# A change to a kernel

A Trainium2 kernel in Tile for eight cores. Each change is traced through the code before it is run; then its result is given, and at the end why.

## The inputs

From the reference program:

~~~python
D_MODEL = 1024
BATCH = 1
SEQ = 1024
DEPTH = 2
D_MIX = 1024
W_GRP = D_MIX // 4
HEAD_DIM = 64
N_HEADS = W_GRP // HEAD_DIM
NSA_DK = 64
CMP_STRIDE = 16
CMP_BLOCK = 2 * CMP_STRIDE
CMP_HIDDEN = 128
SEL_BLOCK = 64
N_SEL = 16
WINDOW = 512
Q_BLOCK = 128
REL_BUCKETS = 32
REL_MAX_EXACT = REL_BUCKETS // 2
REL_MAX_DIST = 128
SGU_CHUNK = 128
CONV_WIDTH = 31
RWKV_LORA = 32
RWKV_GN_EPS = 64e-5
RWKV_SHIFT_W = 3 * W_GRP + 2 * RWKV_LORA
PLE_DIM = 256
NORM_EPS = 1e-6
NEG = -1e30
FORCE = 1e4
PROJ_WIDTHS = [
    W_GRP, NSA_DK, NSA_DK, NSA_DK, NSA_DK, NSA_DK, NSA_DK, 3 * N_HEADS, W_GRP,
    W_GRP, W_GRP, W_GRP,
    W_GRP, W_GRP, W_GRP,
    RWKV_SHIFT_W, W_GRP,
]
N_IN = sum(PROJ_WIDTHS)
kernel_name = "hybrid_nsa_gmlp_conformer_rwkv7_block"
_drawn_inputs = setup_float32
def setup_float32(seed: int = 0) -> dict:
    key = jax.random.key(0)
    ks = iter(jax.random.split(key, 40))
    nrm = lambda shape, s=1.0: s * jax.random.normal(next(ks), shape, jnp.float32)
    D, L, C, H = DEPTH, RWKV_LORA, W_GRP, N_HEADS
    return {
        "x": nrm((BATCH, SEQ, D_MODEL)),
        "p": nrm((DEPTH, BATCH, SEQ, PLE_DIM)),
        "rel_bias": nrm((REL_BUCKETS, N_HEADS), 0.5),
        "w_in": nrm((D, D_MODEL, N_IN), D_MODEL ** -0.5),
        "w_out": nrm((D, D_MIX, D_MODEL), D_MIX ** -0.5),
        "g_pre": 1.0 + nrm((D, D_MODEL), 0.05),
        "g_post": 1.0 + nrm((D, D_MODEL), 0.05),
        "nsa_pos": nrm((D, 2, CMP_BLOCK, NSA_DK), 0.1),
        "nsa_w1": nrm((D, 2, CMP_BLOCK * NSA_DK, CMP_HIDDEN), (CMP_BLOCK * NSA_DK) ** -0.5),
        "nsa_w2": nrm((D, 2, CMP_HIDDEN, NSA_DK), CMP_HIDDEN ** -0.5),
        "sgu_ln_g": 1.0 + nrm((D, C), 0.05),
        "sgu_ln_b": nrm((D, C), 0.02),
        "sgu_w": nrm((D, H, SGU_CHUNK, SGU_CHUNK), SGU_CHUNK ** -0.5),
        "sgu_b": 1.0 + nrm((D, H, SGU_CHUNK), 0.05),
        "conv_w": nrm((D, CONV_WIDTH, C), CONV_WIDTH ** -0.5),
        "conv_b": nrm((D, C), 0.02),
        "conv_ln_g": 1.0 + nrm((D, C), 0.05),
        "conv_ln_b": nrm((D, C), 0.02),
        "conv_pw": nrm((D, C, C), C ** -0.5),
        "conv_pw_b": nrm((D, C), 0.02),
        "rwkv_mu": jax.random.uniform(next(ks), (D, RWKV_SHIFT_W), jnp.float32),
        "rwkv_w0": -2.0 + nrm((D, C), 1.0),
        "rwkv_w_up": nrm((D, L, C), 0.5 * L ** -0.5),
        "rwkv_a0": nrm((D, C), 0.1),
        "rwkv_a_up": nrm((D, L, C), 0.5 * L ** -0.5),
        "rwkv_k_k": 0.85 + nrm((D, C), 0.05),
        "rwkv_k_a": 1.0 + nrm((D, C), 0.05),
        "rwkv_r_k": nrm((D, H, HEAD_DIM), 0.1),
        "rwkv_gn_g": 1.0 + nrm((D, C), 0.05),
        "rwkv_gn_b": nrm((D, C), 0.02),
        "ple_proj": nrm((D, PLE_DIM, D_MODEL), PLE_DIM ** -0.5),
        "ple_gate": nrm((D, D_MODEL, D_MODEL), D_MODEL ** -0.5),
    }
def setup_float32(seed=0):
    import zlib
    import numpy as np
    out = dict(_drawn_inputs(seed))
    spreads = {}
    factors = {'nsa_pos': 3.336,
     'sgu_ln_g': 3.616,
     'sgu_ln_b': 8.0,
     'conv_b': 3.284,
     'conv_ln_b': 6.59,
     'conv_pw_b': 4.051,
     'rwkv_k_k': 3.085,
     'rwkv_gn_b': 4.047}
    for name, (base, spread) in spreads.items():
        noise = np.random.default_rng([zlib.crc32(name.encode()), seed]).standard_normal(out[name].shape)
        drawn = base * np.exp(spread * noise) if base else spread * noise
        out[name] = __import__('jax').numpy.asarray(drawn.astype(out[name].dtype))
    for name, factor in factors.items():
        out[name] = (out[name] * factor).astype(out[name].dtype)
    return out
def setup_inputs():
    return {k: jnp.asarray(v).astype(jnp.bfloat16) for k, v in setup_float32(0).items()}
~~~

## The kernel

This version passes the check below. Parts that the changes do not touch are left out, as marked.

~~~python
import math
import numpy as np
import ml_dtypes
import concourse.bass as bass
import concourse.tile as tile
from concourse import mybir
from concourse.kernels.custom_comms.mesh import tile_mesh_allgather_device
F32 = mybir.dt.float32
BF = mybir.dt.bfloat16
ACT = mybir.ActivationFunctionType
ALU = mybir.AluOpType
AX = mybir.AxisListType
GROUPS = [list(range(8))]
NEG = -1e30
NC = 8
SHIFT = 1040
VL = 2176
E05 = math.exp(-0.5)
GC = math.sqrt(2.0 / math.pi)
def input_shard_spec():
    a = ("core_a", "core_b", "hbm")
    return {"x": (None, a, None), "p": (None, None, a, None)}
def _bucket(n):
    n = np.maximum(n, 0)
    nf = np.maximum(n, 16).astype(np.float32)
    large = 16 + (np.log(nf / np.float32(16)) / np.float32(math.log(8.0)) * np.float32(16)).astype(np.int32)
    large = np.minimum(large, 31)
    return np.where(n < 16, n, large)
def _consts():
    i = np.arange(128)
    s, t = i[:, None], i[None, :]
    ident = (s == t).astype(np.float32)
    anti = (s + t == 127).astype(np.float32)
    m_lt = (s < t).astype(np.float32)
    m_le = (s <= t).astype(np.float32)
    levels = []
    for b in (1, 2, 4, 8, 16, 32, 64):
        levels.append(((s // (2 * b) == t // (2 * b)) & (s % (2 * b) >= b) & (t % (2 * b) < b)).astype(np.float32))
    e = np.arange(VL)
    d = e - SHIFT
    oh = np.zeros((33, VL), np.float32)
    oh[32] = d < 0
    oh[_bucket(d), e] += d >= 0
    wmask = (s >= t).astype(np.float32) * NEG
    shm = (s == t - 1).astype(np.float32) - ident
    mid = (s <= 63).astype(np.float32) * np.ones((128, 128), np.float32)
    c_ex = m_lt - mid
    c_in = m_le - mid
    c_su = (s > t).astype(np.float32)
    w2 = np.stack([(i <= 63), np.ones(128)], 1).astype(np.float32)
    return ident, anti, m_lt, m_le, levels, oh, wmask, shm, c_ex, c_in, c_su, w2
def kernel(tc, ins, outs):
    nc = tc.nc
    bfnp = ml_dtypes.bfloat16
    ident_n, anti_n, m_lt_n, m_le_n, lev_n, oh_n, wmask_n, shm_n, c_ex_n, c_in_n, c_su_n, w2_n = _consts()
    out = outs[0]
    pid = nc.partition_id()
    cb = np.concatenate([m_lt_n, m_le_n, m_lt_n, m_le_n, lev_n[0].T] + lev_n + [wmask_n], 1)
    cba_d = nc.inline_tensor(np.concatenate([ident_n, anti_n, shm_n], 1).astype(bfnp), name="cba")
    cb_d = nc.inline_tensor(cb.astype(bfnp), name="cb")
    cf = np.concatenate([c_ex_n, c_in_n, c_su_n, w2_n], 1)
    cf_d = nc.inline_tensor(cf.astype(np.float32), name="cf")
    oh_d = nc.inline_tensor(oh_n.astype(bfnp), name="oh")
    aug_n = np.zeros((10, 8, 128), np.float32)
    for c in range(8):
        aug_n[c, :] = (7 - np.arange(8) > c)[:, None]
    aug_n[8, 0:6] = 1
    aug_n[9] = NEG
    aug_d = nc.inline_tensor(aug_n.reshape(10, 1024).astype(bfnp), name="aug")
    vec_d = nc.dram_tensor("vec_d", [4, VL], BF)
    from contextlib import ExitStack
    with ExitStack() as es:
        cp = es.enter_context(tc.tile_pool(name="cp", bufs=1))
        wp = es.enter_context(tc.tile_pool(name="wp", bufs=1))
        sp = es.enter_context(tc.tile_pool(name="sp", bufs=1))
        pr_ = es.enter_context(tc.tile_pool(name="pr", bufs=3, space=bass.MemoryType.PSUM))
        pa_ = es.enter_context(tc.tile_pool(name="pa", bufs=1, space=bass.MemoryType.PSUM))
        po = es.enter_context(tc.tile_pool(name="po", bufs=1, space=bass.MemoryType.PSUM))
        pb_ = es.enter_context(tc.tile_pool(name="pb", bufs=1, space=bass.MemoryType.PSUM))
        pw_ = es.enter_context(tc.tile_pool(name="pw", bufs=1, space=bass.MemoryType.PSUM))
        def mr_(shape=(128, 512), dt=F32, name="mr"):
            return alloc(pr_, shape, dt, "r", name, 3)
        aflip = [0]
        def mm(shape=(128, 512), dt=F32, name="mm"):
            aflip[0] ^= 1
            return (ma if aflip[0] else mc)(shape, dt, name)
        def ma(shape=(128, 512), dt=F32, name="mm"):
            return alloc(pa_, shape, dt, "a", name, 1)
        def mc(shape=(128, 512), dt=F32, name="mm"):
            return alloc(pa_, shape, dt, "c", name, 1)
        def mo(shape=(128, 512), dt=F32, name="mo"):
            return alloc(po, shape, dt, "po", name, 1)
        wb = [0]
        def mw(shape=(128, 512), dt=F32, name="mw"):
            wb[0] = 1
            return alloc(pw_, shape, dt, "w", name, 1)
        def mb(shape=(128, 512), dt=F32, name="mb"):
            return alloc(pb_, shape, dt, "b", name, 1)
        ALIAS = {"x1": "every2", "xin": "mix", "tz": "NMQ", "rk": "sq", "DT": "sq", "x1T": "hT", "ysq": "sq", "bon": "lw", "every0": "every2", "mT": "hd", "hal": "kk0", "tc_": "cvt0", "pph": "TT", "zs": "TT", "zm": "NMQ", "swT": "sw", "pT_": "ycT", "k1": "Kt"}
        def t_(shape, dt, name):
            return alloc(sp, shape, dt, ALIAS.get(name, name), name, 1)
        HOP = {"PE": 0.18, "DVE": 0.13, "ACT": 0.13, "POOL": 0.13, "SP": 1.0, "CC": 0.3}
        free = {"PE": 0.0, "DVE": 0.0, "ACT": 0.0, "POOL": 0.0, "SP": 0.0}
        wr, rd = {}, {}
        slots = {}
        dmaq = [0.0]
        outst = []
        lastpool = [None]
        def alloc(pool, shape, dt, tag, name, bufs):
            t = pool.tile(list(shape), dt, tag=tag, name=name) if bufs == 1 else pool.tile(list(shape), dt, tag=tag, bufs=bufs, name=name)
            key = t[:].name
            hist = slots.setdefault(tag, [])
            if len(hist) >= bufs:
                old = hist[-bufs]
                e = max(wr.get(old, (0.0, ""))[0], rd.get(old, 0.0)) + 0.15
                wr[key] = (e, "")
            hist.append(key)
            return t
        def is_ap(x):
            return hasattr(x, "space") and hasattr(x, "name") and hasattr(x, "free_size")
        class Op:
            def __init__(self, eng, name, fn, a, k, pin=True):
                self.t0 = None
                self.eng, self.opname, self.fn, self.a, self.k, self.pin = eng, name, fn, a, k, pin
                aps = [x for x in list(a) + [v for n, v in k.items() if n not in ("accum_out", "out")] if is_ap(x)]
                outs_ = [k[n] for n in ("out", "accum_out") if n in k and is_ap(k[n])]
                if "out" not in k and aps:
                    outs_.append(aps[0])
                    aps = aps[1:]
                self.w, self.r = outs_, aps
                self.wn = [x.name for x in outs_]
                self.rn = [x.name for x in aps]
                self.dur = self.cost()
            def as_(self, t, suffix):
                self.wn = [n + suffix if n == t[:].name else n for n in self.wn]
                return self
            def cost(self):
                if self.eng == "SP":
                    return 0.38
                o = self.w[0] if self.w else None
                e = o.free_size() if o is not None else 0
                if self.eng == "PE":
                    c = e * 0.00052
                    if self.r and self.r[0].dtype == F32:
                        c *= 4
                    return max(c, 0.03)
                ps = any(x.space == bass.MemoryType.PSUM for x in self.w + self.r)
                f4 = ps or any(x.dtype == F32 and x.free_size() > 8 for x in self.w + self.r)
                n_in = max([e] + [x.free_size() for x in self.r])
                if self.eng == "DVE":
                    if self.opname in ("tensor_reduce", "bn_stats", "scalar_tensor_tensor"):
                        return 0.07 + n_in * 0.00105
                    return 0.07 + n_in * (0.00105 if f4 else 0.00052)
                if self.eng == "ACT":
                    return 0.05 + n_in * 0.00085
                if ALU.pow in self.a:
                    return 0.55 if e < 4 else 1.0
                return 0.05 + n_in * (0.0023 if self.opname != "memset" else 0.0005)
            def ready(self):
                t = 0.0
                for n in self.rn:
                    if n in wr:
                        e, g = wr[n]
                        t = max(t, e + (0.0 if g == self.eng else HOP.get(g, 0.0)))
                for n in self.wn:
                    if n in wr:
                        e, g = wr[n]
                        if g != "SP" or self.eng != "SP":
                            t = max(t, e if g == self.eng else e + (0.1 if g else 0.0))
                    if n in rd:
                        t = max(t, rd[n] + 0.1 if self.eng != "PE" else rd[n])
                return t
            def start(self):
                return max(free[self.eng], self.ready())
            def commit(self, s):
                e = s + self.dur
                free[self.eng] = e
                for n in self.rn:
                    rd[n] = max(rd.get(n, 0.0), e)
                if self.eng == "SP":
                    o = self.a[0] if self.a else self.k["out"]
                    src = self.a[1] if len(self.a) > 1 else self.k["in_"]
                    nb = 2.0
                    for d in o.shape:
                        nb *= d
                    inner = src.shape[-1] * 2
                    dur = max(nb / 330e3 * (2.0 if inner <= 256 else 1.0), 0.05)
                    b = max(dmaq[0], s + 1.2)
                    dmaq[0] = b + dur; print("MDL", self.wn, round(s,2), round(b,2), round(b+dur,2))
                    outst.append(b + dur)
                    if len(outst) >= 8:
                        free["SP"] = max(free["SP"], outst[-8])
                    for n in self.wn:
                        wr[n] = (b + dur, "SP")
                    for n in self.rn:
                        rd[n] = max(rd.get(n, 0.0), b + dur)
                    return
                for n in self.wn:
                    wr[n] = (max(e, wr.get(n, (0, ""))[0]), self.eng)
            def emit(self):
                r = self.fn(*self.a, **self.k)
                if self.pin:
                    tc.keep_in_program_order(r)
                if self.eng == "POOL":
                    lastpool[0] = r.ins
        class Gather(Op):
            def __init__(self, out_, in_, stream=None):
                self.t0 = None
                self.eng, self.o, self.i, self.stream = "POOL", out_, in_, stream
                self.wn, self.rn = [out_.name], [in_.name]
                self.dur = 0.1
            def commit(self, s):
                free["POOL"] = s + 0.1
                rd[self.i.name] = max(rd.get(self.i.name, 0.0), s + 1.0)
                nb = 2.0
                for d in self.o.shape:
                    nb *= d
                b = max(dmaq[0], s + 0.6)
                dmaq[0] = b + nb / 360e3
                wr[self.o.name] = (dmaq[0] + 1.3, "CC")
            def emit(self):
                with tc.issue_after(lastpool[0]):
                    tile_mesh_allgather_device(tc, self.o, self.i, "R p f -> S p R f", replica_groups=GROUPS, stream=self.stream)
        def gather(o, i, stream=None):
            return Gather(o, i, stream)
        class need:
            def __init__(self, L, f):
                self.L, self.f = L, f
        class Pin:
            def __init__(self, eng, name):
                self._e, self._n = eng, name
            def __getattr__(self, n):
                f = getattr(self._e, n)
                return lambda *a, **k: Op(self._n, n, f, a, k)
        V, S, G, T, Q = Pin(nc.vector, "DVE"), Pin(nc.scalar, "ACT"), Pin(nc.gpsimd, "POOL"), Pin(nc.tensor, "PE"), Pin(nc.sync, "SP")
        dma = Q.dma_start
        def rsqrt(out_, in_, n):
            yield G.tensor_tensor(out_, in_, mhalf[:, 0:n], ALU.pow)
        x_sb = sp.tile([128, 1024], F32, name="x_sb")
        xin = t_([128, 1024], BF, "xin")
        CB = cp.tile([128, cb.shape[1]], BF, name="CB")
        CBa = cp.tile([128, 384], BF, name="CBa")
        smalls = [cp.tile([74, 128], BF, name=f"small{i}") for i in range(2)]
        IDb = CBa[:, 0:128]
        ANTI = CBa[:, 128:256]
        M_LT, M_LE = CB[:, 0:128], CB[:, 128:256]
        LEV = [CB[:, 640 + 128 * j: 768 + 128 * j] for j in range(7)]
        LEVT = [CB[:, 512:640]]
        rb = cp.tile([33, 4], BF, name="rb")
        ones = cp.tile([128, 128], BF, name="ones")
        mhalf = cp.tile([128, 8], F32, name="mhalf")
        every1 = cp.tile([128, 16, 514], BF, name="every1")
        Sall = cp.tile([128, 8, 2, 64], BF, name="Sall")
        cat = cp.tile([65, 128], BF, name="cat")
        pay = cp.tile([128, 514], BF, name="pay")
        pay2 = cp.tile([128, 384], BF, name="pay2")
        S0 = cp.tile([128, 2, 128], BF, name="S0")
        hid = cp.tile([128, 2, 64], BF, name="hid")
        vc = cp.tile([64, 65], BF, name="vc")
        kcT = cp.tile([97, 64], BF, name="kcT")
        qS = cp.tile([97, 4, 128], BF, name="qS")
        qW = cp.tile([97, 4, 128], BF, name="qW")
        wkS = cp.tile([97, 8, 128], BF, name="wkS")
        wkW = cp.tile([97, 5, 128], BF, name="wkW")
        zE = cp.tile([128, 7, 128], BF, name="zE")
        everyZ = cp.tile([128, 9, 7], BF, name="everyZ")
        zl = cp.tile([128, 7], BF, name="zl")
        halfid = cp.tile([128, 128], BF, name="halfid")
        SM = [cp.tile([128, 74], F32, name=f"sm{i}") for i in range(2)]
        SMB = [cp.tile([128, 74], BF, name=f"smb{i}") for i in range(2)]
        CF = cp.tile([128, cf.shape[1]], F32, name="CF")
        C_EX, C_IN, C_SU, W2 = CF[:, 0:128], CF[:, 128:256], CF[:, 256:384], CF[:, 384:386]
        WMK = CB[:, 1536:1664]
        SHM = CBa[:, 256:384]
        hkR = cp.tile([128, 4, 2, 128], BF, name="hkR")
        hkc_ = cp.tile([64, 4, 128], BF, name="hkc")
        oh_s = wp.tile([33, VL], BF, tag="Wg", name="oh_s")
        vec_s = wp.tile([4, VL], BF, tag="Wp", name="vec_s")
        ROWSA = [("rwkv_k_k", 256), ("rwkv_mu", 832), ("rwkv_k_a", 256)]
        ROWSB = [("rwkv_r_k", 256), ("rwkv_gn_g", 256), ("rwkv_gn_b", 256), ("sgu_ln_g", 256), ("sgu_ln_b", 256),
                 ("conv_ln_g", 256), ("conv_ln_b", 256), ("g_post", 1024)]
        PIECES = (("WR", 0, 2444, 3276), ("WA", 0, 0, 908), ("Wo", 512, 3276, 3532), ("Wo", 0, 1676, 2188),
# ... lines 283 to 285 left out
        LY = [Layer(), Layer()]
# ... lines 287 to 290 left out
        def walloc(L, i, t):
            w = {"WR": 832, "WA": 908, "Wo": 1024, "Wg": 1024}[t]
            if t == "WR":
                big = alloc(wp, [128, 6656], BF, "WR", f"WR{i}", 1)
                L.wt[t] = big[:, 0:8 * 832].rearrange("p (k c) -> p k c", k=8)
            else:
                L.wt[t] = alloc(wp, [128, 8, w], BF, t, f"{t}w{i}", 1)[:]
        def loadw(i, n, step=1):
            L = LY[i]
            t, o, a, b = PIECES[n]
            wsrc = ins["w_in"][i].rearrange("(k p) n -> p k n", p=128)
            for k0 in range(0, 8, step):
                yield dma(L.wt[t][:, k0:k0 + step, o:o + b - a], wsrc[:, k0:k0 + step, a:b])
        def loadrows(i, spec, tag):
            L = LY[i]
            tot = sum(w for _, w in spec)
            rows = alloc(wp, [128, tot], BF, tag, f"{tag}{i}", 1)
            c0 = 0
            for nm, w in spec:
                L.P[nm] = rows[:, c0:c0 + w]
                c0 += w
                a = ins[nm][i]
                src = a.rearrange("a b -> (a b)") if len(a.shape) == 2 else a
                yield dma(L.P[nm], src.unsqueeze(0).to_broadcast([128, src.shape[0]]))
        def load_lora(i):
            lo = alloc(wp, [65, 512], BF, "lora", f"lora{i}", 1)
            yield G.memset(lo[:], 0.0)
            yield dma(lo[0:32, 0:256], ins["rwkv_w_up"][i, :, :])
            yield dma(lo[32:64, 256:512], ins["rwkv_a_up"][i, :, :])
            yield dma(lo[64:65, 0:256], ins["rwkv_w0"][i, :].unsqueeze(0))
            yield dma(lo[64:65, 256:512], ins["rwkv_a0"][i, :].unsqueeze(0))
            LY[i].lo = lo
        def load_w1(i):
            L = LY[i]
            L.w1 = alloc(wp, [128, 32, 128], BF, "w1", f"w1_{i}", 1)
            for a in range(2):
                for q in range(0, 32, 8):
                    yield dma(L.w1[64 * a:64 * a + 64, q:q + 8, :], ins["nsa_w1"][i, a].rearrange("(q d) n -> d q n", d=64)[:, q:q + 8, :])
            L.w2t = cp.tile([128, 2, 64], BF, name=f"w2_{i}")
            yield dma(L.w2t[:], ins["nsa_w2"][i].rearrange("a p d -> p a d"))
            L.pos = t_([64, 64], BF, "pos")
            yield dma(L.pos[:], ins["nsa_pos"][i].rearrange("a q d -> (a q) d"))
        def load_misc(i):
            L = LY[i]
# ... lines 335 to 347 left out
        def load_out(i, which):
            L = LY[i]
            tag, nm = (("Wo", "w_out"), ("Wg", "ple_gate"))[which]
            t = alloc(wp, [128, 8, 1024], BF, tag, f"{nm}{i}", 1)
            for k in range(8):
                yield dma(t[:, k, :], ins[nm][i].rearrange("(k p) n -> p k n", p=128)[:, k, :])
            if which:
                L.Wgt = t
            else:
                L.Wout = t
        def Wc(L, k, c0, c1):
            for (t, o, a, b) in PIECES:
                if a <= c0 and c1 <= b:
                    return L.wt[t][:, k, c0 - a + o:c1 - a + o]
            raise ValueError(c0)
        def proj(L, c0, w, lhs, p_, col=0):
            for k in range(8):
                yield T.matmul(p_[:, col:col + w], lhs(k), Wc(L, k, c0, c0 + w), start=k == 0, stop=k == 7)
            return p_
        def mkgate(L, j, src):
            tt = t_([128, 256], F32, f"gtmp{int(j > 0)}")
            yield S.activation(tt[:], src, ACT.Tanh, scale=0.5)
            yield V.scalar_tensor_tensor(L.gate[:, j, :], tt[:], 1.0, src, ALU.add, ALU.mult)
        def Rgen(i):
            L = LY[i]
            P = L.P
# ... lines 374 to 413 left out
            L.done.add("ex0")
            own = lambda k: hT[:, k, 32:160]
            yield need(L, "ld_WR")
            yield need(L, "ld_rowsA")
# ... lines 418 to 446 left out
            L.done.add("hd")
            plor = mo((64, 128))
            lor = plor[:]
            yield T.matmul(lor, zm[:, 768:832], SHM, start=True, stop=False, skip_group_check=True)
# ... lines 451 to 465 left out
            yield V.tensor_tensor(kk0[:], xk[:, 0:256], P["rwkv_k_k"], ALU.mult)
            pl = mo()
            yield T.matmul(pl[:], cat[:, :], L.lo[:], start=True, stop=True)
            tz = t_([128, 512], F32, "tz")
# ... lines 470 to 483 left out
            yield from rsqrt(rn[:], nrm[:], 4)
            pe = mo()
            yield T.matmul(pe[:, 0:256], C_EX, lw[:], start=True, stop=True)
            yield T.matmul(pe[:, 256:512], C_IN, lw[:], start=True, stop=True)
# ... lines 488 to 514 left out
            TT = t_([128, 2, 4, 128], BF, "TT")
# ... lines 516 to 521 left out
            XX, LT = [], []
            pLs = []
            for s in range(2):
# ... lines 525 to 530 left out
                pLs.append(pL)
            m2 = lambda m: m.unsqueeze(1).to_broadcast([128, 2, 128])
            for s in range(2):
                pL = pLs[s]
# ... lines 535 to 546 left out
            NMQ = t_([128, 4, 3, 128], BF, "NMQ")
            MV = t_([128, 4, 64], BF, "MV")
# ... lines 549 to 552 left out
            DT = t_([128, 2, 128], F32, "DT")
            def nmq(hh):
                j, s = hh // 2, hh % 2
                sl = slice(64 * s, 64 * s + 64)
                p_ = mr_((128, 3, 128))
                yield T.matmul(p_[:, 0, :], TT[sl, j, 2, :], TT[sl, j, 1, :], start=True, stop=True)
                yield T.matmul(p_[:, 1:3, :], TT[sl, j, 3, :], TT[sl, j, 0:2, :], start=True, stop=True)
                yield V.tensor_tensor(NMQ[:, hh].rearrange("p a b -> p (a b)"), p_[:].rearrange("p a b -> p (a b)"), CB[:, 128:512], ALU.mult)
# ... lines 561 to 589 left out
            for lev in range(1, 7):
# ... lines 591 to 600 left out
                for s in range(2):
# ... lines 602 to 610 left out
                    nx = t_([128, 2, 2, 128], BF, f"XX{s}{lev % 2}")
                    f = lambda a: a[:, a0:2].rearrange("p a b c -> p (a b c)")
                    if s == 0:
                        yield V.tensor_tensor(f(nx), f(pxx), f(XX[s]), ALU.add)
# ... lines 615 to 618 left out
                L.done.add(f"X{lev}")
            XTh = lambda hh: XX[hh % 2][:, 1, hh // 2, :]
            pg = [mr_((128, 2, 2, 64)), mr_((128, 2, 2, 64))]
            GH = t_([128, 2, 2, 2, 64], BF, "GH")
            for s in range(2):
# ... lines 624 to 627 left out
                yield (V.tensor_copy if s == 0 else S.copy)(GH[:, s].rearrange("p a b c -> p (a b c)"), pg[s][:].rearrange("p a b c -> p (a b c)"))
            GHh = lambda hh, n: GH[:, hh % 2, hh // 2, n, :]
            L.done.add("GH")
            pa = mr_((128, 2, 2, 64))
# ... lines 632 to 737 left out
        def bonus(i):
            L = LY[i]
# ... lines 740 to 750 left out
            bon = L.bon
            yield G.tensor_tensor(bon[:].rearrange("p (h d) -> p h d", h=4), v_.rearrange("p (h d) -> p h d", h=4),
                            rks[:].unsqueeze(2).to_broadcast([128, 4, 64]), ALU.mult)
            yield G.tensor_tensor(bon[:], bon[:], P["rwkv_gn_b"], ALU.add)
            yield G.tensor_tensor(bon[:], bon[:], L.gate[:, 3, :], ALU.mult)
            L.gg = t_([128, 256], BF, "gg")
            yield G.tensor_tensor(L.gg[:], P["rwkv_gn_g"], L.gate[:, 3, :], ALU.mult)
            L.done.add("bon")
        def lnorm(L, dst, src, gk, bk, eps, nm):
            st = t_([128, 6], F32, nm + "st")
            yield V.bn_stats(st[:], src)
            ag = t_([128, 2], F32, nm + "ag")
            yield V.bn_aggr(ag[:], st[:])
            ve = t_([128, 1], F32, nm + "ve")
            yield V.tensor_scalar(ve[:], ag[:, 1:2], eps, None, ALU.add)
            rv = t_([128, 1], F32, nm + "rv")
            yield from rsqrt(rv[:], ve[:], 1)
            t0 = t_([128, 256], BF, nm + "t0")
            yield V.tensor_scalar(t0[:], src, ag[:, 0:1], rv[:], ALU.subtract, ALU.mult)
            yield V.tensor_tensor(t0[:], t0[:], L.P[gk], ALU.mult)
            yield V.tensor_tensor(dst, t0[:], L.P[bk], ALU.add)
        def F1gen(i):
            L = LY[i]
            P = L.P
            yield need(L, "hT")
            hT = L.hT
            own = lambda k: hT[:, k, 32:160]
            yield need(L, "ld_WA")
            WA = L.wt["WA"]
            pk = mm((128, 384))
            for (c0, w, col) in ((256, 128, 0), (384, 64, 128), (512, 64, 256)):
                for k in range(8):
                    yield T.matmul(pk[0:w, col:col + 128], WA[:, k, c0:c0 + w], own(k), start=k == 0, stop=k == 7)
            yield S.copy(pay[:, 0:128], pk[:, 0:128])
            yield S.copy(pay[0:64, 128:384], pk[0:64, 128:384])
            pv = yield from proj(L, 448, 460, own, mm())
            yield S.copy(pay[:, 384:448], pv[:, 0:64])
            yield S.copy(pay[:, 449:513], pv[:, 128:192])
            yield gather(every1[:, 7:15, :], pay[:], stream="kv")
            L.done.add("kv")
            thg = t_([128, 12], F32, "thg")
            yield S.activation(thg[:], pv[:, 192:204], ACT.Tanh, scale=0.5)
            gts = t_([128, 4, 3], F32, "gts")
            yield from mkgate(L, 0, pv[:, 204:460])
            yield V.tensor_scalar(gts[:].rearrange("p h b -> p (h b)"), thg[:], 1.0, 0.5, ALU.add, ALU.mult)
            pq = mm((64, 4, 128))
            for hh in range(4):
                for k in range(8):
                    yield T.matmul(pq[:, hh, :], WA[:, k, 64 * hh:64 * hh + 64], own(k), start=k == 0, stop=k == 7)
            yield S.mul(qS[0:64], pq[:], 0.125)
            yield V.tensor_copy(qW[0:64], qS[0:64])
            L.done.add("WAfree")
            L.gts = gts
            L.done.add("F1a")
        def attn_tools(L, mk, sfx):
            IDB4 = IDb.unsqueeze(1).to_broadcast([128, 4, 128])
            gts = L.gts
            def neg_rows(mx, q):
                nm = t_([128, 4], BF, "nm" + sfx)
                yield V.tensor_scalar(nm[:], mx, -1e29, -1.0, ALU.max, ALU.mult)
                pr = mk((97, 4, 128))
                for hh in range(4):
                    yield T.matmul(pr[96:97, hh, :], nm[:, hh:hh + 1], IDb, start=True, stop=True)
                yield S.copy(q[96:97].rearrange("p a b -> p (a b)"), pr[96:97].rearrange("p a b -> p (a b)"))
            def finish(po_, br, dst):
                den = t_([128, 4], F32, "den" + sfx)
                yield V.tensor_scalar(den[:], po_[:, :, 64], 1e-30, None, ALU.max)
                yield V.reciprocal(den[:], den[:])
                yield V.tensor_tensor(den[:], den[:], gts[:, :, br], ALU.mult)
                yield V.tensor_tensor(dst, po_[:, :, 0:64], den[:].unsqueeze(2).to_broadcast([128, 4, 64]), ALU.mult)
            def hk(hs, j):
                a = hkR[:, hs, j, :]
                return a.rearrange("p a b -> p (a b)") if hs.stop - hs.start == 1 else a
            def smax(q, kt, nch, spans, mx_):
                for (heads, half, m0, m1) in spans:
                    pm = mk((128, 4, 128))
                    if len(heads) == 1:
                        hh = heads[0]
                        near = [m for m in (nch - 2, nch - 1) if m0 <= m < m1]
                        yield T.matmul(pm[:, 0:m1 - m0], q[0:66, hh, :], kt[0:66, m0:m1, :], start=True, stop=not near)
                        for m in near:
                            yield T.matmul(pm[:, m - m0, :], hk(slice(hh, hh + 1), nch - 1 - m), ANTI, start=False, stop=m == near[-1])
                        yield V.tensor_reduce(mx_[:, hh, half:half + 1], pm[:, 0:m1 - m0].rearrange("p a b -> p (a b)"), AX.X, ALU.max)
                    else:
                        yield T.matmul(pm[:], IDb, WMK.unsqueeze(1).to_broadcast([128, 4, 128]), start=True, stop=False, skip_group_check=True)
                        for hh in heads:
                            yield T.matmul(pm[:, hh, :], q[0:66, hh, :], kt[0:66, m0, :], start=False, stop=hh == 3, skip_group_check=True)
                        yield V.tensor_reduce(mx_[:, :, half], pm[:], AX.X, ALU.max)
            def sexp(br, q, kt, vchunk, nch, pob, dst, mks):
                prev = None
                def pv_(pT, m):
                    for hh in range(4):
                        yield T.matmul(pob[:, hh, :], pT[:, hh, :], vchunk(m), start=(m == 0 and hh == 0),
                                 stop=(m == nch - 1 and hh == 3), skip_group_check=True)
                for m in range(nch):
                    pc = mks[m % len(mks)]((128, 4, 128))
                    j = nch - 1 - m
                    pre = j <= 1 or (nch == 5 and j == 4)
                    if j <= 1:
                        yield T.matmul(pc[:], ANTI, hk(slice(0, 4), j), start=True, stop=False)
                    elif pre:
                        yield T.matmul(pc[:], WMK, IDB4, start=True, stop=False)
                    yield T.matmul(pc[:], kt[:, m, :], q[:], start=not pre, stop=True)
                    pT = alloc(sp, [128, 4, 128], BF, "pT" + sfx, "pT" + sfx, 2)
                    yield S.activation(pT[:], pc[:], ACT.Exp)
                    if prev is not None:
                        yield from pv_(*prev)
                    prev = (pT, m)
                yield from pv_(*prev)
                yield from finish(pob, br, dst)
            return neg_rows, finish, smax, sexp
        def SELgen(i):
            L = LY[i]
            yield need(L, "F1a")
            neg_rows, finish, smax, sexp = attn_tools(L, ma, "s")
            yield V.tensor_copy(wkS[0:64], every1[0:64, bass.ds(pid, 8), 128:256])
            wvS = t_([128, 8, 65], BF, "wvS")
            yield G.tensor_copy(wvS[:], every1[:, bass.ds(pid, 8), 384:449])
            yield need(LY[0], "hk0")
            mx8 = t_([128, 4, 2], F32, "mx8")
            mx = t_([128, 4], F32, "mx")
            yield from smax(qS, wkS, 8, [((hh,), half, 4 * half, 4 * half + 4) for hh in range(4) for half in range(2)], mx8)
            yield V.tensor_reduce(mx[:], mx8[:], AX.X, ALU.max)
            yield from neg_rows(mx[:], qS)
            L.ys = t_([128, 4, 64], F32, "yt")
            yield from sexp(1, qS, wkS, lambda m: wvS[:, m, :], 8, mo((128, 4, 65)), L.ys[:], [ma, mw] if "F2b" in L.done else [ma])
            wb[0] = 0
            L.done.add("sel")
        def CWgen(i):
            L = LY[i]
            yield need(L, "F1a")
            neg_rows, finish, smax, sexp = attn_tools(L, mc, "c")
            yield need(L, "ld_w1")
            pos = L.pos
            pt = mc((128, 64), BF)
            yield T.transpose(pt[0:64, 0:64], pos[:, :], CBa[0:64, 0:64])
            yield S.copy(every1[0:64, 15, 0:32], pt[0:64, 0:32])
            pt2 = mc((128, 64))
            yield T.matmul(pt2[64:128, 0:32], pos[:, :], CBa[0:64, 32:64], start=True, stop=True)
            yield S.copy(every1[64:128, 15, 0:32], pt2[64:128, 0:32])
            hz = t_([128, 2, 64], F32, "hz")
            hth = t_([128, 2, 64], F32, "hth")
            posb = t_([128, 2], F32, "posb")
            w1, w2t = L.w1, L.w2t
            for a in range(2):
                sl = slice(64 * a, 64 * a + 64)
                ph = mc((128, 2, 72))
                kv = every1[sl, 7:16, 0:128].rearrange("p r (n q) -> p r n q", q=16)
                for part in range(2):
                    for q in range(16):
                        yield T.matmul(ph[:, part], w1[sl, 16 * part + q, :], kv[:, :, :, q], start=q == 0, stop=q == 15)
                yield V.tensor_copy(posb[:, a:a + 1], ph[:, 0, 64:65])
                yield V.tensor_tensor(posb[:, a:a + 1], posb[:, a:a + 1], ph[:, 1, 65:66], ALU.add)
                yield V.tensor_scalar(hz[:, a, 0:63], ph[:, 0, 0:63], posb[:, a:a + 1], None, ALU.add)
                yield V.tensor_tensor(hz[:, a, 0:63], hz[:, a, 0:63], ph[:, 1, 1:64], ALU.add)
                yield S.activation(hth[:, a, 0:63], hz[:, a, 0:63], ACT.Tanh, scale=0.5)
                yield V.scalar_tensor_tensor(hid[:, a, 0:63], hth[:, a, 0:63], 1.0, hz[:, a, 0:63], ALU.add, ALU.mult)
            yield S.copy(wkW[0:64], every1[0:64, 3:16][:, bass.ds(pid, 5), 256:384])
            wv = t_([128, 5, 65], BF, "wv")
            yield G.tensor_copy(wv[:], every1[:, 3:16][:, bass.ds(pid, 5), 449:514])
            pkc = mc((128, 128))
            yield T.matmul(pkc[0:64, 0:64], w2t[:, 0, :], hid[:, 0, :], start=True, stop=True)
            yield T.matmul(pkc[0:64, 64:128], hid[:, 1, :], w2t[:, 1, :], start=True, stop=True)
            yield S.mul(kcT[0:64, :], pkc[0:64, 0:64], 0.5)
            yield S.mul(vc[:, 0:64], pkc[0:64, 64:128], 0.5)
            L.done.add("hid")
            yield need(LY[0], "hk0")
            J64 = CBa[0:64, 192:256]
            hkc = hkc_
            pm = mc((128, 4, 64))
            for hh in range(4):
                yield T.matmul(pm[:, hh, :], qS[0:64, hh, :], kcT[0:64, :], start=True, stop=False)
                yield T.matmul(pm[:, hh, :], hkc[:, hh, :], J64, start=False, stop=True)
            mxc = t_([128, 4], F32, "mxc")
            yield V.tensor_reduce(mxc[:], pm[:], AX.X, ALU.max)
            yield from neg_rows(mxc[:], qW)
            pc = mc((128, 512))
            yield T.matmul(pc[0:64, :], J64, hkc[:].rearrange("p h t -> p (h t)"), start=True, stop=False)
            yield T.matmul(pc[0:64, :], kcT[:], qW[:].rearrange("p h t -> p (h t)"), start=False, stop=True)
            ptc = t_([64, 4, 128], BF, "ptc")
            yield S.activation(ptc[:].rearrange("p h t -> p (h t)"), pc[0:64, :], ACT.Exp)
            poc = mc((128, 4, 65))
            for hh in range(4):
                yield T.matmul(poc[:, hh, :], ptc[:, hh, :], vc[:], start=True, stop=True)
            ya = t_([128, 4, 64], F32, "ya")
            yw = t_([128, 4, 64], F32, "yw")
            yield from finish(poc, 0, ya[:])
            mxw = t_([128, 4, 2], F32, "mxw")
            mx = t_([128, 4], F32, "mxc")
            spw = [((hh,), 0, 1, 5) for hh in range(4)] + [((0, 1, 2, 3), 1, 0, 1)]
            yield from smax(qW, wkW, 5, spw, mxw)
            yield V.tensor_reduce(mx[:], mxw[:], AX.X, ALU.max)
            yield from neg_rows(mx[:], qW)
            yield need(L, "mix")
            yield from sexp(2, qW, wkW, lambda m: wv[:, m, :], 5, mc((128, 4, 65)), yw[:], [mr_])
            yield V.tensor_tensor(ya[:], ya[:], yw[:], ALU.add)
            yield need(L, "sel")
            yield V.tensor_tensor(ya[:], ya[:], L.ys[:], ALU.add)
            yield V.tensor_tensor(L.mix[:, 0:256], ya[:].rearrange("p h d -> p (h d)"), L.gate[:, 0, :], ALU.mult)
            L.done.add("F1")
        def F2gen(i):
            L = LY[i]
            P = L.P
            yield need(L, "hT")
            hT = L.hT
            own = lambda k: hT[:, k, 32:160]
            yield need(L, "ld_Wo")
            pzd = yield from proj(L, 3276, 256, own, mb())
            yield from mkgate(L, 3, pzd[:, 0:256])
            L.done.add("zd")
            yield need(L, "halo")
            xc = t_([128, 2, 160], BF, "xc")
            for c in range(2):
                gl = mb((128, 2, 160))
                for n in range(2):
                    c0 = 1676 + 256 * n + 128 * c
                    for k in range(8):
                        yield T.matmul(gl[:, n, :], Wc(L, k, c0, c0 + 128), hT[:, k, :], start=k == 0, stop=k == 7)
                tt = t_([128, 160], F32, "ctmp")
                yield S.activation(tt[:], gl[:, 1, :], ACT.Tanh, scale=0.5)
                yield V.scalar_tensor_tensor(xc[:, c, :], tt[:], 1.0, gl[:, 0, :], ALU.add, ALU.mult)
            L.done.add("lo0")
            if i == 0:
                yield need(L, "ld_sm1")
                yield from smprep(1)
                L.done.add("sm1")
            yield need(L, "dg")
            yield need(L, "ld_misc")
            dg = L.dg
            pcv = mb((128, 256))
            for c in range(2):
                cs = slice(128 * c, 128 * c + 128)
                yield T.matmul(pcv[:, cs], ones[0:1, :], P["conv_b"][:, cs], start=True, stop=False)
                for tap in range(31):
                    yield T.matmul(pcv[:, cs], xc[:, c, 2 + tap:130 + tap], dg[:, c, tap, :], start=False, stop=tap == 30)
            L.done.add("dgfree")
            yc = t_([128, 256], BF, "yc")
            yield from lnorm(L, yc[:], pcv[:, 0:256], "conv_ln_g", "conv_ln_b", 1e-5, "cv")
            pt = mb((128, 2, 128), BF)
            for k in range(2):
                yield T.transpose(pt[:, k, :], L.pin[:, 128 * k:128 * k + 128], IDb)
            pT_ = t_([128, 2, 128], BF, "pT_")
            yield S.copy(pT_[:].rearrange("p a b -> p (a b)"), pt[:].rearrange("p a b -> p (a b)"))
            yield need(L, "ex2b")
            L.pph = t_([128, 1024], BF, "pph")
            for n in range(2):
                q_ = mb()
                for k in range(2):
                    yield T.matmul(q_[:], pT_[:, k, :], L.Wp[:, k, 512 * n:512 * n + 512], start=k == 0, stop=k == 1)
                yield S.mul(L.pph[:, 512 * n:512 * n + 512], q_[:], 0.5)
            tc_ = t_([128, 256], BF, "tc_")
            yield S.activation(tc_[:], yc[:], ACT.Tanh, scale=0.5)
# ... lines 1003 to 1015 left out
        def F2bgen(i):
            L = LY[i]
            P = L.P
            yield need(L, "hT")
            yield need(L, "zd")
            hT = L.hT
            own = lambda k: hT[:, k, 32:160]
            yield need(L, "ld_misc")
            pt = mw((128, 4, 128), BF)
            for hh in range(4):
                yield T.transpose(pt[:, hh, :], L.sw[:, hh, :], IDb)
            swT = t_([128, 4, 128], BF, "swT")
            yield V.tensor_tensor(swT[:], pt[:], M_LE.unsqueeze(1).to_broadcast([128, 4, 128]), ALU.mult)
            wb[0] = 0
            yield need(L, "ld_Wg")
            pz = mw()
            yield from proj(L, 908, 256, own, pz, 0)
            yield from proj(L, 1164, 256, own, pz, 256)
# ... lines 1034 to 1036 left out
            yield S.copy(uvr, pz[:])
            wb[0] = 0
            pg_ = mw()
            yield from proj(L, 1420, 256, own, pg_, 0)
            yield V.tensor_scalar(sqv, sqv, 0.044715, 1.0, ALU.mult, ALU.add)
# ... lines 1042 to 1047 left out
            yield from mkgate(L, 2, pg_[:, 256:512])
            wb[0] = 0
            L.done.add("g2")
            L.done.add("lo1")
            yield need(L, "ld_misc")
            vn = t_([128, 256], BF, "vn")
            yield from lnorm(L, vn[:], uv[:, 256:512], "sgu_ln_g", "sgu_ln_b", 4e-5, "sg")
            psv = mw((128, 256))
            for hh in range(4):
                yield T.matmul(psv[:, 64 * hh:64 * hh + 64], swT[:, hh, :], vn[:, 64 * hh:64 * hh + 64], start=True, stop=True)
            yb = t_([128, 256], BF, "yb")
            for hh in range(4):
                hs = slice(64 * hh, 64 * hh + 64)
                yield V.scalar_tensor_tensor(yb[:, hs], psv[:, hs], SM[i][:, 8 + hh:9 + hh], uv[:, hs], ALU.add, ALU.mult)
            wb[0] = 0
            yield G.tensor_tensor(L.mix[:, 256:512], yb[:], L.gate[:, 1, :], ALU.mult)
            L.done.add("F2b")
        def F3gen(i):
            L = LY[i]
            yield need(L, "F2")
            yield need(L, "F2b")
            yield need(L, "sel")
            yield need(L, "ld_out")
            L.os_ = [mo(), mb()]
            L.mT = t_([128, 8, 128], BF, "mT")
            order = [2, 3, 4, 5, 6, 7, 0, 1]
            for g in range(4):
# ... lines 1075 to 1077 left out
                if g == 3:
                    yield need(L, "F1")
                pt = ma((128, 2, 128), BF)
                for n, k in enumerate(ks):
                    yield T.transpose(pt[:, n, :], L.mix[:, 128 * k:128 * k + 128], IDb)
# ... lines 1083 to 1088 left out
        def smprep(i):
            pt = mb((128, 128), BF)
            yield T.transpose(pt[:, 0:74], smalls[i][:, :], CBa[0:74, 0:74])
            yield V.tensor_copy(SM[i][:], pt[:, 0:74])
            yield V.tensor_copy(SMB[i][:], pt[:, 0:74])
# ... lines 1094 to 1111 left out
        def PGgen():
# ... lines 1113 to 1121 left out
            yield V.memset(every1[:, 15, :], 0.0)
            for t in (qS, qW):
                yield G.memset(t[64:96], 0.0)
            for t in (wkS, wkW):
                yield V.memset(t[64:96], 0.0)
            LY0.done.add("msq")
            yield G.memset(kcT[64:96], 0.0)
            yield G.memset(kcT[96:97, :], 1.0)
            for t in (wkS, wkW):
                yield V.memset(t[96:97], 1.0)
            yield G.memset(pay2[:], 0.0)
# ... lines 1133 to 1137 left out
        def DGgen(i):
            L = LY[i]
# ... lines 1140 to 1152 left out
        def Dgen():
            A, B = LY[0], LY[1]
            def smalls_(i):
                small = smalls[i]
                yield dma(small[0:8, :], ins["g_pre"][i, :].rearrange("(k p) -> k p", p=128))
                yield dma(small[8:12, :], ins["sgu_b"][i, :, :])
                yield dma(small[12:43, :], ins["conv_w"][i, :, 0:128])
                yield dma(small[43:74, :], ins["conv_w"][i, :, 128:256])
            def weave(big, small, n=1):
                small = list(small)
                for b in big:
                    yield b
                    for _ in range(n):
                        if small:
                            yield small.pop(0)
                yield from small
# ... lines 1169 to 1183 left out
            def augs():
                for t in (qS, qW):
                    yield dma(t[65:66].rearrange("p a b -> p (a b)"), aug_d[9:10, 0:512])
                for t, n in ((wkS, 0), (wkW, 3)):
                    f = t[:].rearrange("p a b -> p (a b)")
                    yield dma(f[64:65], aug_d[8:9, 128 * n:])
                    yield dma(f[65:66], aug_d[bass.ds(pid, 1), 128 * n:])
# ... lines 1191 to 1194 left out
            def vecs():
                yield dma(vec_d[:, :], vec_s[:])
                yield dma(hkR[:].rearrange("p h j t -> p h (j t)"), bass.AP(vec_d, SHIFT - 127, [[1, 128], [VL, 4], [1, 256]]))
                yield dma(hkc_[:], bass.AP(vec_d, pid * 128 + (SHIFT - 1039), [[16, 64], [VL, 4], [1, 128]]))
                for t in (qS, qW):
                    yield dma(t[64:65], bass.AP(vec_d, SHIFT + 512, [[1, 1], [VL, 4], [1, 128]]))
            yield from weave(loadw(0, 2, 2), vecs(), 2)
# ... lines 1202 to 1252 left out
        def chain(*gs):
            for g in gs:
                yield from g
        def SELall():
            for i in range(2):
                yield from SELgen(i)
        def CWall():
            for i in range(2):
                yield from CWgen(i)
        def F1all():
            for i in range(2):
                yield need(LY[i], "hT")
                yield from F1gen(i)
        def F2all():
            for i in range(2):
                yield need(LY[i], "hT")
                yield from F2gen(i)
        def F2ball():
            for i in range(2):
                yield from F2bgen(i)
        def Rall():
            for i in range(2):
                yield from Rgen(i)
# ... lines 1276 to 1279 left out
        def fetch(n):
            try:
                pend[n] = next(streams[n][0])
            except StopIteration:
                alive[n], pend[n] = False, None
        hist = []
        def warm(g, st_):
            if wb[0]:
                return
            while hist and hist[0][0] < st_ - 3.4:
                hist.pop(0)
            lack = 4608 - sum(c for _, c in hist)
            n = min(int(0.9 * g / 0.27), max(int(lack / 512), 0), 9)
            if n:
                wps = alloc(pw_, [128, 512], F32, "w", "wps", 1)
                hist.append((st_, 512 * n))
            for _ in range(n):
                tc.keep_in_program_order(nc.tensor.matmul(wps[:].rearrange("p (a b) -> p a b", a=4), IDb, ones[:].unsqueeze(1).to_broadcast([128, 4, 128]), start=True, stop=True))
        AGE = 0.15
        for n in range(len(streams)):
            fetch(n)
        while any(alive):
# ... lines 1302 to 1318 left out
            op = pend[n]
            if op.eng == "PE" and st_ - free["PE"] > 0.3 and "x" in LY[0].done:
                warm(st_ - free["PE"], st_)
            if op.eng == "PE":
                hist.append((st_, op.w[0].free_size() * op.r[0].shape[0] / 128))
            op.emit()
            op.commit(st_); (op.eng != "SP") and print("MOP", op.eng, op.wn, round(st_,2), round(st_+op.dur,2))
            fetch(n)
~~~

## The check

Each version is built for the chip and then run in the instruction-level simulator with its race detector on. The run must end, and the outputs must be finite and agree with the reference within bounds. A version can fail by a data race, a semaphore race, a deadlock, NaN or inf, wrong values, a read of memory that it has not written, or a refusal by the build. The simulator fills memory that was never written with NaN and refuses most reads of bytes that still belong to an earlier tile. Tile gives a tile its slot at its first write; tiles of one tag take their slots in the order in which the code first writes them, while other ready work may be reordered; a deadlock over slots is found when the kernel is built.

## Change 1, to the kernel above

~~~diff
--- before.py
+++ after.py
@@ -99,7 +99,7 @@
         ALIAS = {"x1": "every2", "xin": "mix", "tz": "NMQ", "rk": "sq", "DT": "sq", "x1T": "hT", "ysq": "sq", "bon": "lw", "every0": "every2", "mT": "hd", "hal": "kk0", "tc_": "cvt0", "pph": "TT", "zs": "TT", "zm": "NMQ", "swT": "sw", "pT_": "ycT", "k1": "Kt"}
         def t_(shape, dt, name):
             return alloc(sp, shape, dt, ALIAS.get(name, name), name, 1)
-        HOP = {"PE": 0.18, "DVE": 0.13, "ACT": 0.13, "POOL": 0.13, "SP": 1.0, "CC": 0.3}
+        HOP = {"PE": 0.2, "DVE": 0.17, "ACT": 0.18, "POOL": 0.12, "SP": 1.0, "CC": 0.3}
         free = {"PE": 0.0, "DVE": 0.0, "ACT": 0.0, "POOL": 0.0, "SP": 0.0}
         wr, rd = {}, {}
         slots = {}
@@ -873,8 +873,10 @@
             yield V.tensor_reduce(mx[:], mx8[:], AX.X, ALU.max)
             yield from neg_rows(mx[:], qS)
             L.ys = t_([128, 4, 64], F32, "yt")
-            yield from sexp(1, qS, wkS, lambda m: wvS[:, m, :], 8, mo((128, 4, 65)), L.ys[:], [ma, mw] if "F2b" in L.done else [ma])
-            wb[0] = 0
+            free_w = "F2b" in L.done
+            yield from sexp(1, qS, wkS, lambda m: wvS[:, m, :], 8, mo((128, 4, 65)), L.ys[:], [ma, mw] if free_w else [ma])
+            if free_w:
+                wb[0] = 0
             L.done.add("sel")
         def CWgen(i):
             L = LY[i]
~~~

### Trace

1. The hunks.
 - `HOP`: PE 0.18 to 0.2, DVE 0.13 to 0.17, ACT 0.13 to 0.18, POOL 0.13 to 0.12. Only the host's time estimates change, and through them the emission order of the streams.
 - SELgen: the flag test is named `free_w`. `wb[0] = 0` after `sexp` now runs only if it is true. This concerns PSUM tag "w" (pool `pw_`, one slot) and the filler matmuls of `warm`.

2. Where does `HOP` go? Only `ready()` reads it, as `t = max(t, e + (0.0 if g == self.eng else HOP.get(g, 0.0)))`. No shape, AP, semaphore or operand depends on it. Semaphores come from Tile's dependency tracking of the emitted accesses, so a new interleaving gets its own waits. `HOP.get` still finds all six keys. A changed value can therefore hurt through order: a `need` that is too weak, or a tag whose slots are all taken while a tile on them still has instructions to come.

3. Can data be read before its writer is emitted? `SELgen` waits on "F1a", set after `qS[0:64]` is written and the kv gather emitted. `CWgen` waits on "F1a", "ld_w1", "hk0", "mix" and "sel". `F3gen` waits on "F2", "F2b", "sel", "ld_out" and later "F1". These are logical flags set when the generator advances past the emitted producer, not estimated times. The consumers behind these flags stay ordered at any HOP.

4. Can the banks collide or run short? Tags are r (3), a, c, po, b and w (1 each): 3+2+1+1+1 = 8 banks, with no tile above 2 KiB. The total equals PSUM's 8 banks and the diff adds none.

5. Tags a and c: layer 0 of F1 calls `mm` three times, so pk is on one of a/c, pv on the other, and pq back on the first, assuming no unseen `mm` between them. SEL (`ma`) and CW (`mc`) start after "F1a", when all readers of those tiles are emitted. F1 of layer 1 waits for `hT` of layer 1. F3 takes `ma` after "sel". The two attention streams use different tags.

6. Tag po: could SEL's `mo((128, 4, 65))` be first written between the two halves of R's `plor` group (`start=True, stop=False`)? That would put a PE write waiting for a release whose accessor is later on PE. No printed `need` separates them. SEL's pob, however, comes after the kv gather, `wkS`, "hk0", nine max steps and `neg_rows`, while the printed R uses (plor, pl, pe) stand early in R. The gather alone costs about 2 us in the model; HOP shifts are at most 0.05 per hop. An inversion is not shown, but later R lines and the selection loop are left out, so a residue stays.

7. Tag r: CW's window `sexp` uses `mr_` only after `need(L, "mix")`. It holds one scores tile at a time, and each is read by its Exp immediately after. Three slots serve it; the line setting "mix" is unseen.

8. Now the flag. `mw` sets `wb[0] = 1`; `warm` returns if it is set, otherwise it allocates `wps` on the one "w" slot. Old case: "F2b" not in done, SEL uses `[ma]`, yet clears the flag. If F2b then sat in `proj(L, 1164, 256, own, pz, 256)`, `warm` could write `wps` in front of remaining pz matmuls: `wps` waits for pz, and pz's later matmuls are behind `wps` on PE. The new guard removes that clear.

9. `free_w` false: every m from 0 to 7 uses `ma`, so SEL never touches "w". F2b clears its own flag after the last emitted reader of pt, pz, pg_ and psv. Could it stay 1 for ever? That would merely make `warm` return; no instruction waits on it.

10. `free_w` true: `mks` has two entries; m=0 uses `ma`, m=1 calls `mw` and sets 1, m=7 calls it last. Each tile gets preload or scores matmuls and one Exp before the next m takes the tag. After `finish`, the flag is cleared, with all "w" readers emitted. Does another F2b run in that span? "F2b" was set after psv's last read, and F2b of the next layer waits on its `hT`, which follows F3's "sel" need by the dataflow into the next layer.

11. Is `free_w` stale by use? It was formerly evaluated at the call, likewise before the first `sexp` yield. "F2b" is only added, so True stays true; False merely keeps the safe path. The name does not shadow `free`.

12. Weighing: the flag hunk closes an order-dependent deadlock, and the HOP hunk alters estimates alone. The riskiest new access is a `wps` fill beside F2b's tiles, closed by `if free_w:`. What remains is a slot-order deadlock in unseen streams. A pass is forecast.

Verdict before the run: it passes the check (chance of passing: 83 in 100).

### Result

The version passed the check.

## Why change 1 passed

A near version deadlocked:

~~~text
concourse.bass_interp.DeadlockException: Deadlock detected!
Tile oall0_3117 (needed by I-3120, InstRemoteDMABroadcastHostgenTriggerAnt from custom_comms/mesh.py::135) is waiting for a slot of tag 'Wo' of pool 'wp' (bufs=1); all of that tag's slots are held by w_out1_2395.
Tile wps_2864 (needed by I-2865, InstMatmult from kernel.py::1297) is waiting for a slot of tag 'w' of pool 'pw' (bufs=1); all of that tag's slots are held by mw_2834.
If the tiles on a line above must be live at the same time, raise bufs= for their tag or give some of them another tag.
[cut]
~~~

From that version to this one:

~~~diff
--- before.py
+++ after.py
@@ -874,6 +874,8 @@
             yield from neg_rows(mx[:], qS)
             L.ys = t_([128, 4, 64], F32, "yt")
-            yield from sexp(1, qS, wkS, lambda m: wvS[:, m, :], 8, mo((128, 4, 65)), L.ys[:], [ma, mw] if "F2b" in L.done else [ma])
-            wb[0] = 0
+            free_w = "F2b" in L.done
+            yield from sexp(1, qS, wkS, lambda m: wvS[:, m, :], 8, mo((128, 4, 65)), L.ys[:], [ma, mw] if free_w else [ma])
+            if free_w:
+                wb[0] = 0
             L.done.add("sel")
         def CWgen(i):
~~~

The risky place is the flag `wb[0]`, which keeps `warm` from allocating `wps` on the one slot of tag "w" while an `mw` tile still has instructions to come. `mw` sets it to 1, and F2b clears it after its own last readers, for instance after `yield from mkgate(L, 2, pg_[:, 256:512])`.

SELgen borrows "w" only when "F2b" is already in `L.done`. Otherwise its list is `[ma]`, no SEL tile sits on "w", and in the printed code any 1 in the flag belongs to F2b. Here `if free_w:` leaves that 1 standing, so `warm` returns at `if wb[0]:`.

The near version cleared the flag unconditionally. Its message shows `wps_2864`, needed by a matmul, waiting for tag "w" while `mw_2834` holds the slot. So `warm` placed filler while `mw_2834` still held the slot; `wps` needs that tile's release, and likely the remaining PE work stands behind it in program order. The message does not name that later instruction. The `oall0_3117` line waits for `w_out1_2395`, likely because the stalled matmuls keep the output projection from finishing.

The rule comes from the code and the message: a slot passes on only after all accessors of its tile, and `tc.keep_in_program_order` fixes the pinned PE order.

On a chip. No chip run of this version is shown, and a pass in the simulator leaves that open.

The trace in hindsight. The forecast was right. Step 8 decided it: it found the unguarded clear, `wps` on the one slot and the pz matmuls behind it, which is the shape of the near version's failure. Step 10 closed the other branch.

Two statements are false, and neither changes the forecast. Step 6 puts the gather at about 2 us in the model. `Gather.commit` gives at least 4.8 us: 0.6 before the transfer, 2.9 for 128 x 8 x 514 two-byte elements at 360e3 bytes per us, and 1.3 after it. The longer time only puts SEL's pob later, which is the side the step argued for. Step 2 says that no operand depends on `HOP`. Through the emission order it decides whether "F2b" is in `L.done` when SEL picks `[ma, mw]` or `[ma]`, and through the estimated PE gap it decides how many filler matmuls `warm` emits.

Step 6 left a po inversion open, and step 7 rested on the unseen line that sets "mix". The pass shows that this emission order has no such deadlock; no other `HOP` values are run with this guard. Step 10's claim about the next layer's `hT` rested on left-out lines. Step 8's choice of pz as the live tile was an example; the message names only `mw_2834`.

To carry over. Where a host flag keeps filler off a one-slot PSUM tag, check that each clear is made only by the stream whose tile set it, after that tile's last instruction is emitted, for each branch of a conditional borrow.
